# A change to a kernel

A Trainium2 kernel in raw Bass. Each change is traced through the code before it is run; then its result is given, and at the end why.

## The inputs

From the reference program:

~~~python
D_MODEL = 2048
BATCH = 1
SEQ = 512
DEPTH = 1
DN_HEADS = 8
DN_HEAD_DIM = 128
DN_WIDTH = DN_HEADS * DN_HEAD_DIM
CONV_WIDTH = 4
CHUNK = 64
DA_HEADS = 4
DA_HEAD_DIM = 128
DA_V_DIM = 2 * DA_HEAD_DIM
DA_QK_WIDTH = DA_HEADS * 2 * DA_HEAD_DIM
DA_WIDTH = DA_HEADS * DA_V_DIM
Q_BLOCK = 128
D_MIX = DN_WIDTH + DA_WIDTH
OFF_DN_QKV = 0
OFF_DN_Z = OFF_DN_QKV + 3 * DN_WIDTH
OFF_DN_B = OFF_DN_Z + DN_WIDTH
OFF_DN_A = OFF_DN_B + DN_HEADS
OFF_DA_Q = OFF_DN_A + DN_HEADS
OFF_DA_K = OFF_DA_Q + DA_QK_WIDTH
OFF_DA_V = OFF_DA_K + DA_QK_WIDTH
D_IN = OFF_DA_V + DA_WIDTH
D_FF = (((8 * D_MODEL + 2) // 3 + 255) // 256) * 256
EPS = 1e-6
kernel_name = "hymba_gdn_diffattn_alibi_swiglu"
_drawn_inputs = setup_inputs
def setup_inputs(seed: int = 0) -> dict:
    key = jax.random.key(seed)
    ks = jax.random.split(key, 20)
    f32 = jnp.float32
    L = DEPTH
    def nrm(k, shape, scale):
        return jax.random.normal(k, shape, f32) * scale
    dt = jnp.exp(jax.random.uniform(ks[5], (L, DN_HEADS), f32, math.log(1e-3), math.log(1e-1)))
    return {
        "x": nrm(ks[0], (BATCH, SEQ, D_MODEL), 1.0),
        "attn_norm_w": 1.0 + nrm(ks[1], (L, D_MODEL), 0.02),
        "w_in": nrm(ks[2], (L, D_MODEL, D_IN), D_MODEL ** -0.5),
        "conv_w": nrm(ks[3], (L, CONV_WIDTH, 3 * DN_WIDTH), CONV_WIDTH ** -0.5),
        "a_log": jnp.log(jax.random.uniform(ks[4], (L, DN_HEADS), f32, 1.0, 16.0)),
        "dt_bias": dt + jnp.log(-jnp.expm1(-dt)),
        "dn_norm_w": 1.0 + nrm(ks[6], (L, DN_HEAD_DIM), 0.02),
        "lam_q1": nrm(ks[7], (L, DA_HEAD_DIM), 0.1),
        "lam_k1": nrm(ks[8], (L, DA_HEAD_DIM), 0.1),
        "lam_q2": nrm(ks[9], (L, DA_HEAD_DIM), 0.1),
        "lam_k2": nrm(ks[10], (L, DA_HEAD_DIM), 0.1),
        "da_norm_w": 1.0 + nrm(ks[11], (L, DA_V_DIM), 0.02),
        "w_out": nrm(ks[12], (L, D_MIX, D_MODEL), D_MIX ** -0.5),
        "ffn_norm_w": 1.0 + nrm(ks[13], (L, D_MODEL), 0.02),
        "w_gate": nrm(ks[14], (L, D_MODEL, D_FF), D_MODEL ** -0.5),
        "w_up": nrm(ks[15], (L, D_MODEL, D_FF), D_MODEL ** -0.5),
        "w_down": nrm(ks[16], (L, D_FF, D_MODEL), D_FF ** -0.5),
        "final_norm_w": 1.0 + nrm(ks[17], (D_MODEL,), 0.02),
    }
def setup_inputs(seed=0):
    import zlib
    import numpy as np
    out = dict(_drawn_inputs(seed))
    spreads = {}
    factors = {'dn_norm_w': 7.511,
     'lam_k1': 3.54,
     'lam_q2': 3.453,
     'da_norm_w': 5.502,
     'ffn_norm_w': 4.393,
     'final_norm_w': 2.827}
    for name, (base, spread) in spreads.items():
        noise = np.random.default_rng([zlib.crc32(name.encode()), seed]).standard_normal(out[name].shape)
        drawn = base * np.exp(spread * noise) if base else spread * noise
        out[name] = __import__('jax').numpy.asarray(drawn.astype(out[name].dtype))
    for name, factor in factors.items():
        out[name] = (out[name] * factor).astype(out[name].dtype)
    return out
~~~

## The kernel

This version passes the check below. Parts that the changes do not touch are left out, as marked.

~~~python
import math
from contextlib import ExitStack
import concourse.bass as bass
from concourse import mybir
F32 = mybir.dt.float32
F32R = mybir.dt.float32r
ACT = mybir.ActivationFunctionType
ALU = mybir.AluOpType
AX = mybir.AxisListType
P = 128
T = 512
D = 2048
TB = T // P
KT = D // P
DN_HEADS, DA_HEADS = 8, 4
TAPS = 4
D_FF = 5632
# ... lines 18 to 23 left out
EPS = 1e-6
# ... lines 25 to 28 left out
SLOTS = 4
LEAD = 3
CHUNKS = 4
FF_GROUPS = D_FF // (4 * P)
U_HEADS = 1
U_ATT = U_HEADS + 4 * DN_HEADS
U_OUT = U_ATT + 6 * DA_HEADS
# ... lines 36 to 45 left out
DN_DVE = (["k", "q", "columns", "gaps", "gap_end", "decay_mask", "decay_beta", "m", "a",
# ... lines 47 to 53 stand in the diff
AT_ACT = (["v0", "v1"] + [f"exp{i}" for i in range(8)] + [f"p{k}" for k in range(TB)]
          + ["square0", "square1", "log", "rstd"])
AT_DVE = (["bias"] + [s for i in range(8) for s in (f"score{i}", f"max{i}")] + ["rsum", "rsum_lam"]
          + [s for q in range(TB) for s in (f"p_low{q}", f"p{q}")] + ["o0", "o1"])
PT_OFF = [sum(TB - i for i in range(k)) * P for k in range(TB)]
# ... lines 59 to 66 left out
def build(nc, x, attn_norm_w, w_in, conv_w, a_log, dt_bias, dn_norm_w, lam_q1, lam_k1, lam_q2, lam_k2,
          da_norm_w, w_out, ffn_norm_w, w_gate, w_up, w_down, final_norm_w, out):
    stack = ExitStack()
    def sb(name, shape, dt=F32, where=stack):
        return where.enter_context(nc.sbuf_tensor(name, shape, dt))
    def sem(name):
        return stack.enter_context(nc.semaphore(name))
    with stack:
        bank = [stack.enter_context(nc.psum_tensor(f"bank{i}", [P, 512], F32)) for i in range(8)]
# ... lines 76 to 78 left out
        h_high = sb("h_high", [P, KT, T], F32R)
        h_low = sb("h_low", [P, KT, T], F32R)
        x1 = sb("x1", [P, TB, D])
        mix = x1[:].rearrange("p t (k n) -> p (t k) n", n=T)
        ident = sb("ident", [P, P])
        ones = sb("ones", [P, P])
        part_sq = sb("part_sq", [P, TB, 4])
        ones_r = sb("ones_r", [P, P], F32R)
        small = sb("small", [P, 64])
        conv_rows = sb("conv_rows", [P, P])
        conv_t = sb("conv_t", [P, TAPS, 3, DN_HEADS])
# ... lines 90 to 96 left out
        sum_sq = small[:, 0:4]
        rstd_log = small[:, 4:8]
        rstd = small[:, 8:12]
# ... lines 100 to 124 left out
        level_m, mxs = sq, rs[:, 1, :]
        k_tiles = lambda view, a: view[:, a:a + 2, :]
        qk_sq = k_tiles(mix, 8)
        q_dec, k_dec, bv, m_t = (mix[:, k, :] for k in range(10, 14))
# ... lines 129 to 133 left out
        xi, yi = d("xi", [P, T]), d("yi", [P, T])
# ... lines 135 to 155 left out
        w_row = sb("w_row", [P, D], where=norms)
# ... lines 157 to 162 stand in the diff
        norms.enter_context(ffn)
        hid_high = sb("hid_high", [P, 4, T], F32R, where=ffn)
# ... lines 165 to 170 stand in the diff
        w_high_ready = sem("w_high_ready")
        w_low_ready = sem("w_low_ready")
        chunks_done = sem("chunks_done")
        x_landed = [sem(f"x_landed{t}") for t in range(TB)]
        row_landed = sem("row_landed")
        params_landed = sem("params_landed")
        const_step = sem("const_step")
        dve_const = sem("dve_const")
        norm_sq = sem("norm_sq")
        norm_log = sem("norm_log")
        norm_rstd = sem("norm_rstd")
        norm_sum = sem("norm_sum")
        norm_scaled = sem("norm_scaled")
        norm_diag = sem("norm_diag")
        out_scaled_act = sem("out_scaled_act")
        out_scaled = sem("out_scaled")
        norm_turned = sem("norm_turned")
        norm_high = sem("norm_high")
        norm_low = sem("norm_low")
# ... lines 190 to 193 left out
        param_turned = sem("param_turned")
        conv_ready = sem("conv_ready")
# ... lines 196 to 211 left out
        dn_pe, dn_act, dn_dve, dn_pool = sem("dn_pe"), sem("dn_act"), sem("dn_dve"), sem("dn_pool")
        at_pe, at_act, at_dve = sem("at_pe"), sem("at_act"), sem("at_dve")
        mix_high = sem("mix_high")
        mix_low = sem("mix_low")
        out_added = sem("out_added")
# ... lines 217 to 220 left out
        stored = sem("stored")
# ... lines 222 to 225 left out
            return {"q": 0, "k": DN_WIDTH, "v": 2 * DN_WIDTH, "z": OFF_Z}[kind] + head * P
# ... lines 227 to 232 stand in the diff
            base, i, per = span
            return scale * (base + j) + plus + i * (per * scale)
        def last_halves(span, j):
            return isinstance(span[1], int) and count(span, j + LEAD) >= HALVES
        def half_done(eng, span, j):
            eng.wait_ge(chunks_done, count(span, j + 1, CHUNKS))
        def chunk_done(eng, span, j, c):
            eng.wait_ge(chunks_done, count(span, j, CHUNKS, c + 1))
        S_HEADS = lambda h: (2 * U_HEADS, h, 8)
# ... lines 242 to 247 stand in the diff
        PARAMS = 16 * 10
        by_chunk = lambda t: t.rearrange("p (c i) -> p c i", c=TB)
        @block.sync
        def _(sp):
# ... lines 252 to 259 stand in the diff
                return view[:, :, bass.ds(col, P)]
            def load_head(h):
                for j, kind in enumerate("qkvz"):
# ... lines 263 to 272 left out
                load(u + 1, 1 - U_FF % 2, columns(up_v, n * (4 * P) + fb * P))
# ... lines 274 to 279 stand in the diff
                load_head(h)
            with sp.Fori(0, DA_HEADS) as n:
# ... lines 282 to 287 left out
            with sp.Fori(1, FF_GROUPS) as n:
# ... lines 289 to 291 left out
                for fb in range(1, 4):
# ... lines 293 to 303 stand in the diff
            def const(ins):
# ... lines 305 to 331 left out
            def squares(h):
# ... lines 333 to 337 left out
                pool.tensor_tensor(qk_low[:], qk_sq, qk_high[:].bitcast(F32), ALU.subtract).then_inc(qk_low_ready, 1)
            def head_levels(h):
                pool.wait_ge(dn_dve, after(DN_DVE, h, "m"))
                pool.tensor_tensor(by_chunk(level_m[:, 0, :]), by_chunk(m_t), mask(0), ALU.mult).then_inc(dn_pool, 1)
# ... lines 342 to 348 stand in the diff
                        pool.wait_ge(dn_pool, after(DN_POOL, h, "y0"))
                    pool.tensor_tensor(by_chunk(level_m[:, l % 2, :]), by_chunk(m_t), mask(l), ALU.mult
# ... lines 351 to 355 left out
            head_levels(DN_HEADS - 1)
# ... lines 357 to 375 stand in the diff
                act.dma_start(da_w[:, e:e + 1], da_norm_w[0, e * P:(e + 1) * P].rearrange("(c a) -> c a", a=1)
# ... lines 377 to 414 stand in the diff
            act.wait_ge(lam_step, 4)
            A(lam_exp, lam_dot, ACT.Exp).then_inc(lam_act, 1)
            act.wait_ge(params_landed, PARAMS)
            A(rate, alog_col, ACT.Exp).then_inc(lam_act, 1)
# ... lines 419 to 453 left out
            def dn(gap, h):
# ... lines 455 to 460 left out
                if gap == 2:
                    dve("gaps")
                    A(decay[:], decay[:], ACT.Exp).then_inc(dn_act, 1)
                    dve("gap_end")
                    A(q_dec, bank[4][:], ACT.Exp).then_inc(dn_act, 1)
                    A(ends[:, 1, :], ends[:, 0, :], ACT.Exp).then_inc(dn_act, 1)
# ... lines 467 to 473 stand in the diff
                        A(v_new[:, c % 2, :], bank[6][:, c * P:(c + 1) * P], ACT.Copy).then_inc(dn_act, 1)
                if gap == 29:
                    pe("o3")
                    A(sq[:, 0, :], bank[3][:], ACT.Square).then_inc(dn_act, 1)
# ... lines 478 to 512 left out
            def att(gap, n):
                def pe(name):
                    act.wait_ge(at_pe, after(AT_PE, n, name))
                if gap == 0:
                    for e in range(2):
                        pe(f"v_turn{e}")
                        A(v_tok[:, :, e * P:(e + 1) * P], bank[2 + e][:].rearrange("p (b c) -> p b c", b=TB), ACT.Copy
                          ).then_inc(at_act, 1)
                for i, (m, qb) in enumerate(SC):
                    if gap == 2 + 2 * i:
                        act.wait_ge(at_dve, after(AT_DVE, n, f"max{i}"))
                        e = ex[:, m, ex_block(qb)]
                        A(e, e, ACT.Exp, bias=neg_max[:, i:i + 1], accum_out=row_sum[:, i:i + 1]).then_inc(at_act, 1)
                for k in range(TB):
                    if gap == 22 + 2 * k:
                        pe(f"p_turn{k}")
                        w = (TB - k) * P
                        A(p_t[:, PT_OFF[k]:PT_OFF[k] + w], bank[2 + k % 2][:, 0:w], ACT.Copy).then_inc(at_act, 1)
                if gap == 31:
                    for e in range(2):
                        pe(f"pv{e}")
                        A(att_sq[:, e, :], bank[4 + e][:], ACT.Square).then_inc(at_act, 1)
                if gap == 33:
                    pe("squares")
                    A(att_rs[:, 0, :], bank[2][:], ACT.Ln, scale=1.0 / (2 * P), bias=EPS).then_inc(at_act, 1)
                    act.wait_ge(at_act, after(AT_ACT, n, "log"))
                    A(att_rs[:, 1, :], att_rs[:, 0, :], ACT.Exp, scale=-0.5).then_inc(at_act, 1)
            def head_window(h, before):
                span = S_HEADS(h)
                for gap in range(8 * CHUNKS):
                    if gap % CHUNKS == 0:
                        high(span, gap // CHUNKS)
# ... lines 545 to 551 stand in the diff
                        if gap == 3:
                            z_out(before)
# ... lines 554 to 591 left out
            with act.Fori(1, DA_HEADS) as n:
                att_window(n, n - 1)
# ... lines 594 to 621 stand in the diff
                    act.wait_ge(hid_ready, 4 * n + fb - 1)
                A(gate_act[:, fb % 2, :], bank[2 + 2 * (fb % 2)][:], ACT.Silu).then_inc(gate_ready, 1)
            def hidden_high(n, fb):
                act.wait_ge(hid_ready, 4 * n + fb + 1)
                A(hid_high[:, fb, :], hidden[:, fb % 2, :], ACT.Copy).then_inc(hid_high_ready, 1)
# ... lines 627 to 648 left out
                        hidden_high(n, (j - 12) // 4)
# ... lines 650 to 664 stand in the diff
            def low(span, j):
                if last_halves(span, j):
                    return
                s = span[0] + j + LEAD
                dve.wait_ge(w_high_ready, count(span, j + LEAD + 1))
                V.tensor_tensor(w_low[:, s % SLOTS, :], raw[:, (s // 2) % 2, (s % 2) * HALF:(s % 2 + 1) * HALF],
                                w_high[:, s % SLOTS, :].bitcast(F32), ALU.subtract).then_inc(w_low_ready, 1)
# ... lines 672 to 677 left out
            def times_row(r, t, cols_of):
                V.tensor_tensor(xn[:, t, cols_of], x1[:, t, cols_of], w_row[:, cols_of], ALU.mult).then_inc(norm_scaled, 1)
            def diagonals(r, pair):
# ... lines 681 to 689 stand in the diff
                    for g in range(4):
                        dve.wait_ge(norm_high, 16 * r + 4 * t + g + 1)
                        at = (slice(None), slice(4 * g, 4 * g + 4), slice(t * P, (t + 1) * P))
# ... lines 693 to 705 left out
            for i in range(2):
                V.tensor_tensor(lam_v[:, 2 * i, :], lam_v[:, 2 * i, :], lam_v[:, 2 * i + 1, :], ALU.mult).then_inc(lam_step, 1)
                dve.wait_ge(lam_step, 2 * i + 1)
                V.tensor_reduce(lam_dot[:, i:i + 1], lam_v[:, 2 * i, :], AX.X, ALU.add).then_inc(lam_step, 1)
            dve.wait_ge(lam_act, 1)
# ... lines 711 to 718 stand in the diff
                if isinstance(h, int):
                    dve.wait_ge(conv_ready, 1)
# ... lines 721 to 777 left out
            def dn(gap, h):
# ... lines 779 to 827 left out
                for l in range(1, 7):
                    if gap == 6 + 2 * l:
                        if l < 6:
                            pe(f"xmx{l}")
                            V.tensor_tensor(xi[:], xi[:], bank[4][:], ALU.subtract).then_inc(dn_dve, 1)
                        if l < 5:
                            own(f"x{l}")
# ... lines 835 to 841 stand in the diff
                        pe(f"ks{c}")
                        V.scalar_tensor_tensor(out=resid[:], in0=bank[2][:, at], scalar=nbg_col[:, c:c + 1], in1=bv[:, at],
                                               op0=ALU.mult, op1=ALU.add).then_inc(dn_dve, 1)
# ... lines 845 to 858 left out
            def att(gap, n):
# ... lines 860 to 891 left out
                if gap == 33:
                    act("rstd")
                    for e in range(2):
                        if isinstance(n, int):
                            to = att_o[:, e, :]
                        else:
                            to = mix[:, bass.ds(2 * n + DN_HEADS + e, 1), :].rearrange("p a n -> p (a n)")
                        V.scalar_tensor_tensor(out=to, in0=bank[4 + e][:], scalar=da_w[:, e:e + 1],
                                               in1=att_rs[:, 1, :], op0=ALU.mult, op1=ALU.mult).then_inc(at_dve, 1)
# ... lines 901 to 914 stand in the diff
                    if gap % CHUNKS == 1:
                        low(span, gap // CHUNKS)
# ... lines 917 to 923 left out
            def att_window(n, before):
                span = S_ATT(n)
                for gap in range(12 * CHUNKS):
# ... lines 927 to 931 left out
                    if gap % CHUNKS == 1:
                        low(span, gap // CHUNKS)
# ... lines 934 to 954 stand in the diff
                        V.tensor_tensor(h_low[:, KT - 2 + e, :], att_o[:, e, :], h_high[:, KT - 2 + e, :].bitcast(F32),
# ... lines 956 to 974 stand in the diff
                V.tensor_tensor(hidden[:, fb % 2, :], gate_act[:, fb % 2, :], bank[3 + 2 * (fb % 2)][:], ALU.mult
# ... lines 976 to 1002 left out
            half_done(dve, S_END, -1)
            product(FF_GROUPS - 1, 3)
# ... lines 1005 to 1031 stand in the diff
            def turn(out_ap, in_ap, n=P):
                return nc.tensor.transpose(out_ap, in_ap, ident[0:n, 0:n])
            def three(out_ap, stat, mov, start, stop):
                M(out_ap, stat[0], mov[0], start=start, stop=False, skip_group_check=True)
                M(out_ap, stat[0], mov[1], start=False, stop=False, skip_group_check=True)
                return M(out_ap, stat[1], mov[0], start=False, stop=stop, skip_group_check=True)
# ... lines 1038 to 1041 left out
            def column_chunk(span, j, c, b, part):
# ... lines 1043 to 1045 left out
                for kk in (2 * c, 2 * c + 1):
                    k = 8 * part + kk
# ... lines 1048 to 1069 stand in the diff
                            at = slice((4 * g + k) * P, (4 * g + k + 1) * P)
# ... lines 1071 to 1079 stand in the diff
                    column_chunk((0, 0, 4), j, c, 0, j)
            def gates_turned():
                pe.wait_ge(ba_dve, 6)
                for i, rows in enumerate((gates, betas)):
                    for c in range(TB):
                        last = turn(bank[2][:, (4 * i + c) * 16:(4 * i + c + 1) * 16], rows[:, c * P:(c + 1) * P], 16)
# ... lines 1086 to 1094 left out
            def dn(gap, h):
# ... lines 1096 to 1099 left out
                def pool(name):
                    pe.wait_ge(dn_pool, after(DN_POOL, h, name))
                def chunks(b, stat, mov):
                    for c in range(TB):
# ... lines 1104 to 1109 stand in the diff
                    last.then_inc(dn_pe, 1)
                if gap == 0:
                    pe.wait_ge(rows_picked, 2 * h + 1)
                    M(bank[4][:], ones_r[0:48, :], picked[:, 0, :], start=True, stop=True).then_inc(dn_pe, 1)
# ... lines 1114 to 1124 left out
                if gap == 4:
                    dve("gap_end")
                    act("decay_start")
# ... lines 1128 to 1139 stand in the diff
                            dve("k_dec")
                        else:
# ... lines 1142 to 1149 stand in the diff
                        dve(f"s{c - 1}")
                        M(bank[2][:, at], kT[:, at], state[:], start=True, stop=True).then_inc(dn_pe, 1)
# ... lines 1152 to 1222 left out
            def head_window(h, before):
                span = S_HEADS(h)
                for gap in range(8 * CHUNKS):
                    j, c = divmod(gap, CHUNKS)
                    if gap % 8 == 0:
# ... lines 1228 to 1233 stand in the diff
                        dn(gap, before)
# ... lines 1235 to 1261 left out
            h_parts = (h_high, h_low)
            pe.wait_ge(att_pre_ready, 6 * DA_HEADS)
            for gap in range(16 * CHUNKS):
                j, t = divmod(gap, CHUNKS)
                if j < 4 and t == 0:
# ... lines 1267 to 1282 stand in the diff
                    pe.wait_ge(hid_ready, 4 * n + fb - 1)
# ... lines 1284 to 1292 stand in the diff
                        row_chunk(span, j0 + j, t, (hid_high, hid_low), 2 * (j % 2), j % 2 == 0, j % 2 == 1)
            for fb in range(4):
                pair(S_FF0, 4 * fb, 0, fb)
            with pe.Fori(1, FF_GROUPS) as n:
                pair(S_FF(n), 0, n, 0)
# ... lines 1298 to 1304 stand in the diff
def kernel(**inputs):
# ... lines 1306 to 1319 left out
~~~

## The check

Each version is built for the chip and then run in the instruction-level simulator with its race detector on. The run must end, and the outputs must be finite and agree with the reference within bounds. A version can fail by a data race, a semaphore race, a deadlock, NaN or inf, wrong values, a read of memory that it has not written, or a refusal by the build. The simulator fills memory that was never written with NaN and refuses most reads of bytes that still belong to an earlier tile. The race detector takes semaphore waits and drains, with what follows from them, as order. Queue order serves between TensorE's matmuls and transposes, except in the row-tile case below; on another engine it does not order a compute instruction's write after an earlier compute instruction's read, whatever the distance. It also counts as data races, when nothing orders them, two engines on one PSUM bank and 32-partition quadrant, reads included; two matmuls from different row tiles of one tiling mode into one bank and quadrant; and two Pool instructions in which different Q7 cores both read or both write the same 16 partitions, the cores being counted from each operand's start partition. A wait on an engine's compute instruction covers its earlier compute instructions. Most reads of SBUF or PSUM bytes last written under another tensor's name are refused, padding included.

## Change 1, to the kernel above

~~~diff
--- before.py
+++ after.py
@@ -47,7 +47,7 @@
            "bv", "k_dec", "chunk_decay", "q_dec", "x0"]
           + [s for l in range(1, 6) for s in (f"x{l}", f"y{l}")] + ["y6"]
           + ["s0"] + [s for c in (1, 2) for s in (f"r{c}", f"s{c}")] + ["r3", "o_scaled", "o"])
-DN_POOL = ["level0", "y0"] + [f"level{l}" for l in range(1, 7)]
+DN_POOL = ["level0", "y0"] + [f"level{l}" for l in range(1, 6)]
 SC = [(m, qb) for m in range(2) for qb in range(TB)]
 AT_PE = (["v_turn0", "v_turn1"] + [f"score{i}" for i in range(8)] + [f"p_turn{k}" for k in range(TB)]
          + ["pv0", "pv1", "squares"])
@@ -157,6 +157,7 @@
         turning = ExitStack()
         norms.enter_context(turning)
         xn = sb("xn", [P, TB, D], where=turning)
+        squares_out = sb("squares_out", [P, T], where=turning)
         diag = sb("diag", [P, TB, P], where=turning)
         turning.close()
         ffn = ExitStack()
@@ -165,6 +166,7 @@
         hid_low = sb("hid_low", [P, 4, T], F32R, where=ffn)
         gate_act = sb("gate_act", [P, 2, T], where=ffn)
         hidden = sb("hidden", [P, 2, T], where=ffn)
+        last_squares = sb("last_squares", [P, T], where=ffn)
         ffn.close()
         norms.close()
         raw_landed = [sem("raw_landed0"), sem("raw_landed1")]
@@ -227,6 +229,9 @@
         def att_column(u, head):
             return (OFF_V, OFF_V + P, OFF_Q, OFF_K, OFF_Q + P, OFF_K + P)[u] + head * 2 * P
         OUT_BANKS = (0, 1, 6, 7)
+        PAIR = (slice(0, 2), slice(2, 4))
+        ADDED_END = 32 + 16 * (FF_GROUPS - 1)
+        END_BANKS = (OUT_BANKS[0:2], OUT_BANKS[2:4])
         NORM_BANKS = ((2, 3, 4, 5), OUT_BANKS)
         block = stack.enter_context(nc.Block())
         def count(span, j, scale=1, plus=0):
@@ -242,6 +247,7 @@
         S_ATT = lambda n: (2 * U_ATT, n, 12)
         S_OUT0 = (2 * U_OUT, 0, 4)
         S_OUT1 = lambda g: (2 * U_OUT + 16, g, 4)
+        S_OUT1_LAST = (2 * U_OUT + 28, 0, 4)
         S_FF0 = (2 * U_FF, 0, 24)
         S_FF = lambda n: (2 * U_FF + 16 - 24, n, 24)
         S_END = (HALVES - 8, 0, 8)
@@ -252,8 +258,6 @@
             def load(u, slot, src, blocks=KT):
                 if not isinstance(u, int) or u >= 2:
                     sp.wait_ge(w_low_ready, 2 * u - 2)
-                else:
-                    sp.wait_ge(x_landed[2 + u], 16)
                 sp.dma_start(raw[:, slot, :].rearrange("p (k n) -> p k n", k=blocks), src
                              ).then_inc(raw_landed[slot], 16)
             def columns(view, col):
@@ -274,6 +278,10 @@
             def load_down(u, n):
                 for c in range(4):
                     load(u + c, (U_FF + c) % 2, down_v[:, bass.ds(n * 4, 4), c * T:(c + 1) * T], 4)
+            for t in range(TB):
+                sp.dma_start(x1[:, t, :], x[0, t * P:(t + 1) * P, :]).then_inc(x_landed[t], 16)
+                if t == 1:
+                    sp.dma_start(w_row[:], attn_norm_w[0:1, :].to_broadcast([P, D])).then_inc(row_landed, 16)
             load(0, 0, columns(in_v, OFF_B))
             load_head(0)
             with sp.Fori(1, DN_HEADS) as h:
@@ -293,11 +301,11 @@
                     load_pair(u + 4 + 2 * fb, n, fb)
             load_down(UNITS - 4, FF_GROUPS - 1)
             for t in range(TB):
-                if t < 2:
-                    sp.wait_ge(out_scaled_act, t + 1)
-                sp.wait_ge(out_scaled, (1, 2, 4, 6)[t])
-                sp.dma_start(out[0, t * P:(t + 1) * P, :], x1[:, t, :]).then_inc(stored, 16)
-            sp.wait_ge(stored, 16 * TB)
+                for i, scaled in enumerate((out_scaled_act, out_scaled)):
+                    sp.wait_ge(scaled, t + 1)
+                    at = slice(i * (D // 2), (i + 1) * (D // 2))
+                    sp.dma_start(out[0, t * P:(t + 1) * P, at], x1[:, t, at]).then_inc(stored, 16)
+            sp.wait_ge(stored, 2 * 16 * TB)
         @block.gpsimd
         def _(pool):
             steps = [0]
@@ -342,7 +350,7 @@
                 pool.wait_ge(dn_pool, after(DN_POOL, h, "level0"))
                 pool.tensor_tensor(by_chunk(yi[:]), ident[:].rearrange("p (c i) -> p c i", c=1).to_broadcast([P, TB, P]),
                                    by_chunk(level_m[:, 0, :]), ALU.subtract).then_inc(dn_pool, 1)
-                for l in range(1, 7):
+                for l in range(1, 6):
                     if l >= 3:
                         pool.wait_ge(dn_pe, after(DN_PE, h, f"mx{l - 2}"))
                     if l == 2:
@@ -357,19 +365,45 @@
         @block.scalar
         def _(act):
             A = nc.scalar.activation
-            def high(span, j):
+            def high(span, j, by_block=False):
                 if last_halves(span, j):
                     return
                 s = span[0] + j + LEAD
                 act.wait_ge(raw_landed[(s // 2) % 2], 16 * (s // 4 + 1) + span[1] * (span[2] * 4))
-                if not isinstance(span[1], int) or s >= SLOTS:
+                if by_block:
+                    act.wait_ge(chunks_done, CHUNKS * span[0] + CHUNKS * 3 + (j + LEAD - SLOTS) + 1)
+                elif not isinstance(span[1], int) or s >= SLOTS:
                     half_done(act, span, j + LEAD - SLOTS)
                 A(w_high[:, s % SLOTS, :], raw[:, (s // 2) % 2, (s % 2) * HALF:(s % 2 + 1) * HALF], ACT.Copy
                   ).then_inc(w_high_ready, 1)
-            for t in range(TB):
-                act.dma_start(x1[:, t, :], x[0, t * P:(t + 1) * P, :]).then_inc(x_landed[t], 16)
-                if t == 0:
-                    act.dma_start(w_row[:], attn_norm_w[0:1, :].to_broadcast([P, D])).then_inc(row_landed, 16)
+            def rstds(r, i, two):
+                if r == 0:
+                    act.wait_ge(norm_sq, 2 * i + 2)
+                else:
+                    act.wait_ge(norm_sum, 2 * (r - 1) + i + 1)
+                if r > 0:
+                    act.wait_ge(norm_diag, 4 * r)
+                A(rstd_log[:, two], sum_sq[:, two], ACT.Ln, scale=1.0 / D, bias=EPS).then_inc(norm_log, 1)
+                act.wait_ge(norm_log, 2 * r + i + 1)
+                A(rstd[:, two], rstd_log[:, two], ACT.Exp, scale=-0.5).then_inc(norm_rstd, 1)
+            def high_parts(r):
+                for t in range(TB):
+                    for g in range(4):
+                        act.wait_ge(norm_turned, 16 * r + 4 * t + g + 1)
+                        A(h_high[:, 4 * g:4 * g + 4, t * P:(t + 1) * P],
+                          bank[NORM_BANKS[t % 2][g]][:].rearrange("p (k i) -> p k i", k=4), ACT.Copy).then_inc(norm_high, 1)
+            def group_square(to, t, g, added, squared):
+                act.wait_ge(out_added, added)
+                act.wait_ge(norm_sq, squared)
+                A(to[:], x1[:, t, bass.ds(g * T, T)], ACT.Square, accum_out=part_sq[:, t, bass.ds(g, 1)]
+                  ).then_inc(norm_sq, 1)
+            act.wait_ge(dve_const, 2)
+            for pair in range(2):
+                for t in (2 * pair, 2 * pair + 1):
+                    act.wait_ge(x_landed[t], 16)
+                    A(h_low[:, 4 * t:4 * t + 4, :].rearrange("p k n -> p (k n)"), x1[:, t, :], ACT.Square,
+                      accum_out=sum_sq[:, t:t + 1]).then_inc(norm_sq, 1)
+                rstds(0, pair, PAIR[pair])
             act.dma_start(conv_rows[0:TAPS * 24, :], conv_w[0].rearrange("t (b c) -> (t b) c", c=P)).then_inc(params_landed, 16)
             act.dma_start(dn_w[:], dn_norm_w[0].rearrange("(c a) -> c a", a=1)).then_inc(params_landed, 16)
             for e in range(2):
@@ -377,38 +411,8 @@
                               ).then_inc(params_landed, 16)
             for i, v in enumerate((lam_q1, lam_k1, lam_q2, lam_k2)):
                 act.dma_start(lam_v[:, i, :], v[0:1, :].to_broadcast([P, P])).then_inc(params_landed, 16)
-            act.wait_ge(dve_const, 2)
             act.dma_start(dt_col[8:16, :], dt_bias[0].rearrange("(c a) -> c a", a=1)).then_inc(params_landed, 16)
             act.dma_start(alog_col[8:16, :], a_log[0].rearrange("(c a) -> c a", a=1)).then_inc(params_landed, 16)
-            def rstds(r, pair):
-                two = slice(2 * pair, 2 * pair + 2)
-                if r == 0:
-                    act.wait_ge(norm_sq, 2 * pair + 2)
-                else:
-                    act.wait_ge(norm_sum, 2 * r - 1 + pair)
-                if r > 0:
-                    act.wait_ge(norm_diag, 4 * r)
-                A(rstd_log[:, two], sum_sq[:, two], ACT.Ln, scale=1.0 / D, bias=EPS).then_inc(norm_log, 1)
-                act.wait_ge(norm_log, 2 * r + pair + 1)
-                A(rstd[:, two], rstd_log[:, two], ACT.Exp, scale=-0.5).then_inc(norm_rstd, 1)
-            def high_parts(r):
-                for t in range(TB):
-                    for g in range(4):
-                        act.wait_ge(norm_turned, 16 * r + 4 * t + g + 1)
-                        A(h_high[:, 4 * g:4 * g + 4, t * P:(t + 1) * P],
-                          bank[NORM_BANKS[t % 2][g]][:].rearrange("p (k i) -> p k i", k=4), ACT.Copy).then_inc(norm_high, 1)
-            def group_square(r, t, g, added):
-                act.wait_ge(out_added, added + t + 1)
-                if not isinstance(g, int) or r > 1 or g > 0:
-                    act.wait_ge(norm_sq, TB + 16 * (r - 1) + 4 * g + t - 3)
-                A(bank[2 + t][:], x1[:, t, bass.ds(g * T, T)], ACT.Square, accum_out=part_sq[:, t, bass.ds(g, 1)]
-                  ).then_inc(norm_sq, 1)
-            for pair in range(2):
-                for t in (2 * pair, 2 * pair + 1):
-                    act.wait_ge(x_landed[t], 16)
-                    A(h_low[:, 4 * t:4 * t + 4, :].rearrange("p k n -> p (k n)"), x1[:, t, :], ACT.Square,
-                      accum_out=sum_sq[:, t:t + 1]).then_inc(norm_sq, 1)
-                rstds(0, pair)
             high_parts(0)
             for j in range(-LEAD, 0):
                 high((0, 0, 4), j)
@@ -467,7 +471,10 @@
                 for l in range(1, 7):
                     if gap == 5 + 2 * l:
                         pe(f"mx{l}")
-                        A(mxs, bank[3][:], ACT.Copy).then_inc(dn_act, 1)
+                        if l < 6:
+                            A(mxs, bank[3][:], ACT.Copy).then_inc(dn_act, 1)
+                        else:
+                            A(mxs[64:P, 0:T // 2], bank[3][0:64, 0:T // 2], ACT.Copy).then_inc(dn_act, 1)
                 for c in range(TB):
                     if gap == 19 + 3 * c:
                         pe(f"vn{c}")
@@ -545,7 +552,7 @@
                     if before is None:
                         if gap == 0:
                             gates_beta()
-                        if gap == 4:
+                        if gap == 13:
                             gate_columns()
                     else:
                         dn(gap, before)
@@ -594,28 +601,40 @@
             half_done(act, S_OUT0, -1)
             att_out(DA_HEADS - 1, 5)
             act.wait_ge(at_dve, all_done(AT_DVE, DA_HEADS - 1))
-            for k in range(0, KT - 2, 2):
+            def mix_split(k):
                 A(h_high[:, k:k + 2, :], mix[:, k:k + 2, :], ACT.Copy).then_inc(mix_high, 1)
-            act.wait_ge(mix_low, 7)
-            for t in range(TB):
-                act.dma_start(x1[:, t, :], x[0, t * P:(t + 1) * P, :]).then_inc(x_landed[t], 16)
+            mix_split(0)
+            mix_split(2)
             for gap in range(16 * CHUNKS):
                 if gap % CHUNKS == 0:
                     high(S_OUT0, gap // CHUNKS)
                 att(gap, DA_HEADS - 1)
+                if gap < 5:
+                    mix_split(4 + 2 * gap)
+                if gap == 6:
+                    act.wait_ge(mix_low, 7)
+                    for t in range(TB):
+                        act.dma_start(x1[:, t, :], x[0, t * P:(t + 1) * P, :]).then_inc(x_landed[t], 16)
                 if gap == 35:
                     for e in range(2):
                         act.wait_ge(at_dve, after(AT_DVE, DA_HEADS - 1, f"o{e}"))
                         A(h_high[:, KT - 2 + e, :], att_o[:, e, :], ACT.Copy).then_inc(mix_high, 1)
             act.wait_ge(at_dve, all_done(AT_DVE, DA_HEADS))
             act.dma_start(w_row[:], ffn_norm_w[0:1, :].to_broadcast([P, D])).then_inc(row_landed, 16)
-            with act.Fori(0, 4) as g:
+            with act.Fori(0, 3) as g:
                 for j in range(4):
                     high(S_OUT1(g), j)
                 for t in range(TB):
-                    group_square(1, t, g, 4 * g + 16)
-            for pair in range(2):
-                rstds(1, pair)
+                    group_square(squares_out, t, g, 4 * g + 16 + t + 1, TB + 4 * g + t)
+            high(S_OUT1_LAST, 0)
+            for t in range(TB):
+                if t == 3:
+                    for j in (1, 2):
+                        high(S_OUT1_LAST, j, by_block=True)
+                group_square(squares_out, t, 3, 28 + t + 1, TB + 12 + t)
+                if t % 2 == 1:
+                    rstds(1, t // 2, PAIR[t // 2])
+            high(S_OUT1_LAST, 3, by_block=True)
             high_parts(1)
             def gate_out(n, fb):
                 if not isinstance(n, int) or 4 * n + fb >= 2:
@@ -650,15 +669,17 @@
             hidden_high(FF_GROUPS - 1, 3)
             for j in range(8):
                 high(S_END, j)
-                if j % 2 == 1:
+                if j in (1, 3):
                     for t in range(TB):
-                        group_square(2, t, j // 2, 32 + 16 * (FF_GROUPS - 1) + 4 * (j // 2))
-            for pair in range(2):
-                rstds(2, pair)
-            for t in range(2):
-                act.wait_ge(norm_rstd, 5)
-                act.wait_ge(norm_scaled, TB + 16 + 12)
-                A(x1[:, t, 0:D - T], x1[:, t, 0:D - T], ACT.Copy, scale=rstd[:, t:t + 1]).then_inc(out_scaled_act, 1)
+                        group_square(last_squares, t, j // 2, ADDED_END + 4 * (j // 2) + t + 1,
+                                     TB + 16 + 4 * (j // 2) + t)
+            for t in range(TB):
+                for c in (2, 3):
+                    group_square(last_squares, t, c, ADDED_END + 8 + 2 * t + c - 1, TB + 16 + 8 + 2 * t + c - 2)
+                rstds(2, t, slice(t, t + 1))
+                act.wait_ge(norm_rstd, 4 + t + 1)
+                act.wait_ge(norm_scaled, TB + 16 + 8)
+                A(x1[:, t, 0:D // 2], x1[:, t, 0:D // 2], ACT.Copy, scale=rstd[:, t:t + 1]).then_inc(out_scaled_act, 1)
         @block.vector
         def _(dve):
             V = nc.vector
@@ -681,9 +702,8 @@
                 dve.wait_ge(norm_rstd, 2 * r + pair + 1)
                 for t in (2 * pair, 2 * pair + 1):
                     V.tensor_scalar(diag[:, t, :], ident[:], rstd[:, t:t + 1], None, ALU.mult).then_inc(norm_diag, 1)
-            def sums(r, pair, n):
+            def sums(two, n):
                 dve.wait_ge(norm_sq, n)
-                two = slice(2 * pair, 2 * pair + 2)
                 V.tensor_reduce(sum_sq[:, two], part_sq[:, two, :], AX.X, ALU.add).then_inc(norm_sum, 1)
             def low_parts(r):
                 for t in range(TB):
@@ -711,8 +731,6 @@
             V.scalar_tensor_tensor(out=lam, in0=lam_exp[:, 0:1], scalar=LAM_INIT, in1=lam_exp[:, 1:2],
                                    op0=ALU.add, op1=ALU.subtract).then_inc(lam_step, 1)
             V.tensor_scalar(da_w[:], da_w[:], 1.0 - LAM_INIT, None, ALU.mult).then_inc(lam_step, 1)
-            dve.wait_ge(param_turned, 1)
-            V.tensor_copy(conv_t[:].rearrange("p t j h -> p (t j h)"), bank[7][:, 0:TAPS * 24]).then_inc(conv_ready, 1)
             low((0, 0, 4), 0)
             low((0, 0, 4), 1)
             def pick_taps(h):
@@ -835,7 +853,12 @@
                             V.transpose(yi[:], xi[:]).then_inc(dn_dve, 1)
                         else:
                             pe(f"xmx_turn{l}")
-                            V.tensor_tensor(yi[:], yi[:], bank[5][:], ALU.subtract).then_inc(dn_dve, 1)
+                            if l == 5:
+                                to, turned = yi[:], bank[5][:]
+                            else:
+                                to = by_chunk(yi[0:64, :])[:, :, 64:P]
+                                turned = by_chunk(bank[5][0:64, 0:T // 2])
+                            V.tensor_tensor(to, to, turned, ALU.subtract).then_inc(dn_dve, 1)
                 for c in range(TB):
                     at = slice(c * P, (c + 1) * P)
                     if gap == 18 + 3 * c and c > 0:
@@ -901,14 +924,18 @@
             def head_window(h, before):
                 span = S_HEADS(h)
                 for gap in range(8 * CHUNKS):
-                    if gap == 0:
+                    if gap == 6 and before is None:
+                        dve.wait_ge(param_turned, 1)
+                        V.tensor_copy(conv_t[:].rearrange("p t j h -> p (t j h)"), bank[7][:, 0:TAPS * 24]
+                                      ).then_inc(conv_ready, 1)
+                    if gap == 6:
                         pick_taps(h)
                     if gap == 24:
                         pick_rows(h, before)
                     if before is None:
                         if gap == 0:
                             gates_beta()
-                        if gap == 4:
+                        if gap == 13:
                             gate_columns()
                     else:
                         dn(gap, before)
@@ -934,21 +961,25 @@
             att_window(0, None)
             with dve.Fori(1, DA_HEADS) as n:
                 att_window(n, n - 1)
-            for k in range(0, KT - 2, 2):
+            def mix_split(k):
                 dve.wait_ge(mix_high, k // 2 + 1)
                 V.tensor_tensor(h_low[:, k:k + 2, :], mix[:, k:k + 2, :], h_high[:, k:k + 2, :].bitcast(F32),
                                 ALU.subtract).then_inc(mix_low, 1)
-            def add_block(span, j, t, cols_of, x_loaded=False):
+            mix_split(0)
+            mix_split(2)
+            def add_block(span, j, t, cols_of, x_loaded=False, c=None, b=None):
                 if x_loaded:
                     dve.wait_ge(x_landed[t], 32)
-                chunk_done(dve, span, j, t)
+                chunk_done(dve, span, j, t if c is None else c)
                 at = x1[:, t, cols_of]
-                V.tensor_tensor(at, at, bank[OUT_BANKS[t]][:], ALU.add).then_inc(out_added, 1)
+                V.tensor_tensor(at, at, bank[OUT_BANKS[t] if b is None else b][:], ALU.add).then_inc(out_added, 1)
             for gap in range(16 * CHUNKS):
                 j = gap // CHUNKS
                 if gap % CHUNKS == 0:
                     low(S_OUT0, j)
                 att(gap, DA_HEADS - 1)
+                if gap < 5:
+                    mix_split(4 + 2 * gap)
                 if gap == 35:
                     for e in range(2):
                         dve.wait_ge(mix_high, 8 + e)
@@ -956,19 +987,28 @@
                                         ALU.subtract).then_inc(mix_low, 1)
                 if j % 4 == 3:
                     add_block(S_OUT0, j, gap % CHUNKS, slice(j // 4 * T, (j // 4 + 1) * T), x_loaded=True)
-            with dve.Fori(0, 4) as g:
+            def out_times_row(g, t):
+                dve.wait_ge(row_landed, 32)
+                dve.wait_ge(out_added, 4 * g + 16 + t + 1)
+                times_row(1, t, bass.ds(g * T, T))
+            with dve.Fori(0, 3) as g:
                 for j in range(4):
                     low(S_OUT1(g), j)
                 for t in range(TB):
                     add_block(S_OUT1(g), 3, t, bass.ds(g * T, T))
                 for t in range(TB):
-                    dve.wait_ge(row_landed, 32)
-                    dve.wait_ge(out_added, 4 * g + 16 + t + 1)
-                    times_row(1, t, bass.ds(g * T, T))
-            for pair in range(2):
-                sums(1, pair, 4 + 12 + 2 * pair + 2)
-            for pair in range(2):
-                diagonals(1, pair)
+                    out_times_row(g, t)
+            low(S_OUT1_LAST, 0)
+            for t in range(TB):
+                if t == 3:
+                    for j in (1, 2):
+                        low(S_OUT1_LAST, j)
+                add_block(S_OUT1_LAST, t, t, slice(D - T, D), c=3)
+                out_times_row(3, t)
+                if t % 2 == 1:
+                    sums(PAIR[t // 2], TB + 12 + t + 1)
+                    diagonals(1, t // 2)
+            low(S_OUT1_LAST, 3)
             low_parts(1)
             def product(n, fb):
                 dve.wait_ge(gate_ready, 4 * n + fb + 1)
@@ -1005,27 +1045,28 @@
             hidden_low(FF_GROUPS - 1, 3)
             for j in range(8):
                 low(S_END, j)
-                if j % 2 == 1:
+                if j in (1, 3):
                     for t in range(TB):
                         add_block(S_END, j, t, slice(j // 2 * T, (j // 2 + 1) * T))
-                    if j == 1:
-                        dve.wait_ge(row_landed, 48)
-                if j % 2 == 0 and j > 0:
+                if j in (2, 4):
+                    dve.wait_ge(row_landed, 48)
                     c = j // 2 - 1
                     for t in range(TB):
                         dve.wait_ge(norm_sq, TB + 16 + 4 * c + t + 1)
                         at = slice(c * T, (c + 1) * T)
                         V.tensor_tensor(x1[:, t, at], x1[:, t, at], w_row[:, at], ALU.mult).then_inc(norm_scaled, 1)
-            for pair in range(2):
-                sums(2, pair, TB + 16 + 12 + 2 * pair + 2)
-            for t in range(TB):
-                dve.wait_ge(norm_rstd, 2 * 2 + t // 2 + 1)
-                at = slice(D - T, D)
+            def scale_block(t):
+                dve.wait_ge(norm_rstd, 4 + t + 1)
+                at = slice(D // 2, D)
                 V.scalar_tensor_tensor(out=x1[:, t, at], in0=x1[:, t, at], scalar=rstd[:, t:t + 1], in1=w_row[:, at],
                                        op0=ALU.mult, op1=ALU.mult).then_inc(out_scaled, 1)
-                if t >= 2:
-                    V.tensor_scalar(x1[:, t, 0:D - T], x1[:, t, 0:D - T], rstd[:, t:t + 1], None, ALU.mult
-                                    ).then_inc(out_scaled, 1)
+            for t in range(TB):
+                add_block(S_END, 4 + t, t, slice(2 * T, 3 * T), c=1, b=END_BANKS[t % 2][0])
+                if t > 0:
+                    scale_block(t - 1)
+                add_block(S_END, 4 + t, t, slice(3 * T, D), c=3, b=END_BANKS[t % 2][1])
+                sums(slice(t, t + 1), TB + 16 + 8 + 2 * t + 2)
+            scale_block(TB - 1)
         @block.tensor
         def _(pe):
             M = nc.tensor.matmul
@@ -1048,22 +1089,24 @@
                     last = three(bank[b][:], weights(slot, slice(kk * P, (kk + 1) * P)), (h_high[:, k, :], h_low[:, k, :]),
                                  k == 0, k == KT - 1)
                 last.then_inc(chunks_done, 1)
-            def row_chunk(span, j, t, acts, k0, start, stop):
+            def row_chunk(span, j, t, acts, k0, start, stop, b=None):
                 slot = (span[0] + j) % SLOTS
                 if t == 0:
                     half_ready(span, j)
                 for kk in range(2):
-                    last = three(bank[OUT_BANKS[t]][:], tuple(a[:, k0 + kk, t * P:(t + 1) * P] for a in acts),
+                    last = three(bank[OUT_BANKS[t] if b is None else b][:], tuple(a[:, k0 + kk, t * P:(t + 1) * P] for a in acts),
                                  weights(slot, slice(kk * T, (kk + 1) * T)), start and kk == 0, stop and kk == 1)
                 last.then_inc(chunks_done, 1)
             pe.wait_ge(const_step, CONSTS)
             pe.wait_ge(dve_const, 3)
             def norm(r, scaled):
                 for t in range(TB):
-                    pe.wait_ge(norm_scaled, scaled if r else t + 1)
+                    pe.wait_ge(norm_scaled, scaled + t + 1)
                     pe.wait_ge(norm_diag, TB * r + t + 1)
                     for g in range(4):
                         b = NORM_BANKS[t % 2][g]
+                        if r == 1 and t == 1 and g == 0:
+                            pe.wait_ge(out_added, 32)
                         if t >= 2:
                             pe.wait_ge(norm_low, 16 * r + 4 * (t - 2) + g + 1)
                         for k in range(4):
@@ -1071,9 +1114,6 @@
                             last = M(bank[b][:, k * P:(k + 1) * P], xn[:, t, at], diag[:, t, :], start=True, stop=True)
                         last.then_inc(norm_turned, 1)
             norm(0, 0)
-            pe.wait_ge(params_landed, PARAMS)
-            pe.wait_ge(norm_low, 16)
-            turn(bank[7][:, 0:TAPS * 24], conv_rows[0:TAPS * 24, :], TAPS * 24).then_inc(param_turned, 1)
             pe.wait_ge(norm_low, 16)
             for j in range(2):
                 for c in range(CHUNKS):
@@ -1104,6 +1144,10 @@
                         at = slice(c * P, (c + 1) * P)
                         last = M(bank[b][:, at], stat[:, at], mov[:, at], start=True, stop=True)
                     last.then_inc(dn_pe, 1)
+                def halves(b, stat, mov):
+                    for c in range(TB):
+                        last = M(bank[b][0:64, c * 64:(c + 1) * 64], stat(c), mov(c), start=True, stop=True)
+                    last.then_inc(dn_pe, 1)
                 def turns(b, src):
                     for c in range(TB):
                         last = turn(bank[b][:, c * P:(c + 1) * P], src[:, c * P:(c + 1) * P])
@@ -1128,12 +1172,16 @@
                     turns(4, kT[:])
                 for l in range(1, 7):
                     if gap == 5 + 2 * l:
-                        pool(f"level{l}")
+                        if l < 6:
+                            pool(f"level{l}")
                         if l == 1:
                             dve("x0")
                         else:
                             dve(f"x{l - 1}")
-                        chunks(3, level_m[:, l % 2, :], xi[:])
+                        if l < 6:
+                            chunks(3, level_m[:, l % 2, :], xi[:])
+                        else:
+                            halves(3, lambda c: m_t[:, c * P + 64:(c + 1) * P], lambda c: xi[:, c * P:c * P + 64])
                     if gap == 6 + 2 * l:
                         act(f"mx{l}")
                         if l == 1:
@@ -1142,8 +1190,10 @@
                             dve(f"y{l - 1}")
                         if l < 6:
                             chunks(4, yi[:], mxs)
-                        if l > 4:
+                        if l == 5:
                             chunks(5, mxs, yi[:])
+                        if l == 6:
+                            halves(5, lambda c: mxs[:, c * 64:(c + 1) * 64], lambda c: yi[:, c * P + 64:(c + 1) * P])
                 for c in range(TB):
                     at = slice(c * P, (c + 1) * P)
                     if gap == 18 + 3 * c and c > 0:
@@ -1228,6 +1278,9 @@
                         head_unit_ready(h, gap // 8)
                     column_chunk(span, j, c, (U_HEADS + j // 2) % 2, j % 2)
                     if before is None:
+                        if gap == 2:
+                            pe.wait_ge(params_landed, PARAMS)
+                            turn(bank[7][:, 0:TAPS * 24], conv_rows[0:TAPS * 24, :], TAPS * 24).then_inc(param_turned, 1)
                         if gap == 12:
                             gates_turned()
                     else:
@@ -1267,16 +1320,23 @@
                     pe.wait_ge(mix_low, j + 1)
                 if j % 4 == 0 and j > 0:
                     pe.wait_ge(out_added, j - 4 + t + 1)
+                if gap == 0:
+                    att(gap, DA_HEADS - 1)
                 row_chunk(S_OUT0, j, t, h_parts, 2 * (j % 4), j % 4 == 0, j % 4 == 3)
-                att(gap, DA_HEADS - 1)
+                if gap > 0:
+                    att(gap, DA_HEADS - 1)
             pe.wait_ge(mix_low, 9)
-            with pe.Fori(0, 4) as g:
+            with pe.Fori(0, 3) as g:
                 for j in range(4):
                     for t in range(TB):
                         if j == 0:
                             pe.wait_ge(out_added, 4 * g + 12 + t + 1)
                         row_chunk(S_OUT1(g), j, t, h_parts, 8 + 2 * j, j == 0, j == 3)
-            norm(1, TB + 16)
+            for t in range(TB):
+                pe.wait_ge(out_added, 24 + t + 1)
+                for j in range(4):
+                    row_chunk(S_OUT1_LAST, j, t, h_parts, 8 + 2 * j, j == 0, j == 3)
+            norm(1, TB + 12)
             pe.wait_ge(norm_low, 32)
             def pair(span, j0, n, fb):
                 if not isinstance(n, int) or 4 * n + fb >= 2:
@@ -1284,9 +1344,9 @@
                 for j in range(4):
                     for c in range(CHUNKS):
                         column_chunk(span, j0 + j, c, 2 + 2 * (fb % 2) + j // 2, j % 2)
-            def down(span, j0, n, added):
+            def down(span, j0, n, added, halves=8):
                 pe.wait_ge(hid_low_ready, 4 * n + 4)
-                for j in range(8):
+                for j in range(halves):
                     for t in range(TB):
                         if j % 2 == 0:
                             pe.wait_ge(out_added, added + 4 * (j // 2) - 4 + t + 1)
@@ -1298,7 +1358,12 @@
                 down(S_FF(n), 4, n - 1, 16 * n + 16)
                 for fb in range(1, 4):
                     pair(S_FF(n), 8 + 4 * fb, n, fb)
-            down(S_END, 0, FF_GROUPS - 1, 32 + 16 * (FF_GROUPS - 1))
+            down(S_END, 0, FF_GROUPS - 1, ADDED_END, halves=4)
+            for t in range(TB):
+                pe.wait_ge(out_added, ADDED_END + (4 + 2, 8, 8 + 2, 8 + 4)[t])
+                for j in range(4, 8):
+                    row_chunk(S_END, j, t, (hid_high, hid_low), 2 * (j % 2), j % 2 == 0, j % 2 == 1,
+                              b=END_BANKS[t % 2][j // 2 - 2])
     return nc
 _INS = ["x", "attn_norm_w", "w_in", "conv_w", "a_log", "dt_bias", "dn_norm_w", "lam_q1", "lam_k1", "lam_q2", "lam_k2",
         "da_norm_w", "w_out", "ffn_norm_w", "w_gate", "w_up", "w_down", "final_norm_w"]
~~~

### Trace

1. Hunks in order.
- `DN_POOL` loses `level6`.
- `squares_out` (2 KiB) goes between `xn` and `diag`; `last_squares` joins `ffn`.
- Constants `PAIR`, `ADDED_END`, `END_BANKS` and `S_OUT1_LAST` are added.
- SP loads x and `w_row`, and `load` drops its `x_landed` wait.
- Stores become two halves per t.
- Pool runs levels 1 to 5.
- ACT: `high` gains `by_block`; `rstds` and `group_square` are re-indexed; the squares precede the parameter DMAs.
- The `mx6` copy is a quarter block moved to partitions 64-127.
- `gate_columns` moves to gap 13, `pick_taps` to gap 6, and the conv turn to PE gap 2.
- `mix_split` is spread over gaps 0-4.
- The last output group and the last two down column blocks run t-major.

2. Level 6 algebra. `halves(3, m_t[:, c*P+64:...], xi[:, c*P:c*P+64])` gives [M21 M22] times the left columns of X. X after x5 is block diagonal in 64s, so this is M21·X11, 64 by 64, at `bank[3][0:64, c*64:...]`. ACT puts it at `mxs[64:P, c*64:...]`. `halves(5, ...)` contracts all 128 partitions, and rows 0-63 of `mxs` still hold mx5. Does that spoil the result? Those rows meet `yi[0:64, 64:P]` of each chunk, the block that only level 6 fills. From y1 to y4, `yi` comes from the 32-block transpose of `xi`, zero there; y5 subtracts products with exact zeros there. Finite times zero closes it. The result X11ᵀM21ᵀX22ᵀ belongs at rows 0-63, columns 64-127, exactly `to`. Bank columns 0-255 split into four 64s match `turned`.

3. Level 6 order. PE waits `x5` for `xi`. `m_t` was complete before Pool's level0, and earlier pool waits cover that. Bank 3's old reader mx5 is covered by PE's `act("mx5")` at gap 16. ACT overwrites `mxs` after `pe("mx6")`, which covers the earlier xmx_turn5 read. Bank 5 is reused after `dve("y5")`. The next head's `m` write follows later PE work of that head. Pool increments seven times (level0, y0, five levels), the new list length. Partition starts 0 and 64 with 64 partitions suit ACT and DVE; the second DVE input is the only PSUM one. A left-out wait naming level6 cannot be seen.

4. Start. SP increments each `x_landed[t]` by 16 and `row_landed` by 16. Raw slots 0 and 1 have no earlier user, so the dropped wait leaves no hazard. ACT waits `dve_const` 2 before both the accumulations and the dt/alog DMAs. Ten parameter DMAs still total 160.

5. Conv turn. PE reached head 0 after `norm_low` 16, so bank 7 is evacuated. Gap 2 waits PARAMS, whose DMAs ACT issued before `high_parts(0)`. DVE gap 6 waits `param_turned`, increments `conv_ready`, then runs `pick_taps`. Unit q ends only at gap 7, so its convolution needs the taps later. Does the move to gap 6 overwrite taps in use? The previous head's v ended at gap 23 of its window; the exact tap readers are left out. `gate_columns` at gap 13 follows PE's `gates_turned` at gap 12; `pick_rows` stays at 24.

6. Mix. Two splits precede the loop and five (4, 6, 8, 10, 12) fall in gaps 0-4, making 7 increments. ACT gap 6 waits `mix_low` 7, which covers DVE's reads and, through `mix_high`, ACT's, before x overwrites `x1`. Deadlock? PE gap 0 runs `att` before the row chunk; gap 4 needs `mix_low` 2, from before the loop; gap 8 needs 3, from DVE gap 0, which needs only ACT gap 0 and the v turns. Gap 12 needs 4, from gap 1. The first x add is at gap 12, after ACT's gap 6, whose waits are on scores that PE issues without more of `mix_low`. No cycle appears.

7. Output groups 0-2. `norm_sq` starts at 4; `group_square` waits 4+4g+t, every earlier write to `squares_out`. Its first write waits `out_added` 17 and follows `at_dve` all done, which settles the aliased attention bytes. The buffer is never read.

8. Last output group. PE waits 24+t+1, the g=2 add of that bank. Chunks complete four per t; `add_block(..., t, t, ..., c=3)` waits base+4t+4. Weights: `high(LAST, 1, by_block)` refills half 0's slot after base+13, the t=3 read of half 0; j=2 waits 14 and j=3 waits 15. Half 3 comes from `high(LAST, 0)`. FF0's j=0 then waits for all 16. DVE's lows at t=3 wait for ACT's highs, which precede ACT's square for t=3, so no mutual wait forms.

9. Norm 1. Sums wait 18 and 20; squares reach 18 and 20 at t=1 and t=3. `rstds` waits `norm_sum` 1 and 2; diagonals wait `norm_rstd` 3 and 4. PE waits `norm_scaled` 16+t+1: 4 from round 0, 12 from g=0..2, then t's own. At t=1 the OUT banks are entered after `out_added` 32. At t=0 banks 2-5 have no square writes any more, and their attention readers are covered through `mix_low` 9.

10. Tail on PE. ADDED_END is 192. `down(..., halves=4)` leaves blocks 0 and 1. Then t=0 uses banks 0,1 after 198, covering the j=3 adds of t=0 and 1; t=1 uses 6,7 after 200; t=2 uses 0,1 after 202; t=3 uses 6,7 after 204. Adds run block 2 then block 3 for each t, so 201-202 are t=0's and 203-204 t=1's. The four halves sit in four slots, and `high` returns for j≥5, so nothing refills them while t=1..3 read. Half 7 is prepared at j=4 after half 3, before PE needs it.

11. Tail counts. DVE waits chunk +2 (c=1) and +4 (c=3) in each set of four. Squares wait 28+2t and 29+2t with `out_added` 192+9+2t and +10+2t. `sums` waits 30+2t; `norm_sum` gives 3+t, as `rstds(2, t)` asks. `norm_log` 5+t and `norm_rstd` 5+t match. `norm_scaled` reaches 4+16+8=28 before ACT scales columns 0-1023. `scale_block(t)` overwrites columns 1024-2047 only after `norm_rstd` 5+t, past ACT's square reads. DVE issues sums(t) before the next add, so ACT is never starved. `part_sq` reuse in round 2 follows `norm_sum` 2, waited on in round 1. `rstd` reuse has `norm_diag` 8.

12. Stores. Each half waits its own counter at t+1, eight stores total 128, equal to the last wait. `last_squares` lies over `xn` bytes PE finished with long before, and is only written.

13. Weighing. No fault was met. The riskiest new access is PE's full-height read of `mxs` with stale rows at level 6, closed by the zero block of `yi` and `act("mx6")`; next is the t-major slot refill, closed by base+13 to base+15. Unseen tap readers and the final `w_row` load leave some doubt. The forecast is that the version passes.

Verdict before the run: it passes the check (chance of passing: 83 in 100).

### Result

The version passed the check.

## Why change 1 passed

A near version failed with a data race:

~~~text
RaceCondition: Single-core race (core 0)
WRITE(small) without proper synchronization with prior op WRITE(small) which is DVE instruction #2, but this WRITE is only synchronized with DVE instructions through #0.
Prior Instruction I-1792 : DVE Memset out=[dt.float32@small_set:[[64, 128], [1, 64]]] mode=Const constant=0  update:S[dve_const]++1
Current Instruction I-597 : ACT Activation wait:S[x_landed0]>=16 out=[dt.float32r@h_low_set:[[8192, 128], [1, 2048]], dt.float32@small_set:[[64, 128], [1, 1]]] in=[dt.float32@x1_set:[[8192, 128], [1, 2048]], 0, 1, 0] func=ActivationFunctionType.Square  update:S[norm_sq]++1
~~~

From that version to this one (the hunks that bear on the fault; 6 others are left out):

~~~diff
--- before.py
+++ after.py
@@ -399,4 +398,5 @@
                 A(to[:], x1[:, t, bass.ds(g * T, T)], ACT.Square, accum_out=part_sq[:, t, bass.ds(g, 1)]
                   ).then_inc(norm_sq, 1)
+            act.wait_ge(dve_const, 2)
             for pair in range(2):
                 for t in (2 * pair, 2 * pair + 1):
@@ -412,5 +412,4 @@
             for i, v in enumerate((lam_q1, lam_k1, lam_q2, lam_k2)):
                 act.dma_start(lam_v[:, i, :], v[0:1, :].to_broadcast([P, P])).then_inc(params_landed, 16)
-            act.wait_ge(dve_const, 2)
             act.dma_start(dt_col[8:16, :], dt_bias[0].rearrange("(c a) -> c a", a=1)).then_inc(params_landed, 16)
             act.dma_start(alog_col[8:16, :], a_log[0].rearrange("(c a) -> c a", a=1)).then_inc(params_landed, 16)
~~~

The place most easily broken is the start of the ACT queue. The change moves the x squares ahead of the parameter DMAs, and each square writes its `accum_out=sum_sq[:, t:t + 1]`, a slice of `small`. DVE clears `small` with a Memset at start-up. ACT and DVE are separate streams, so only a semaphore orders these two writes. `act.wait_ge(dve_const, 2)` now stands directly before the squares loop and does so.

The near version left that wait behind the lam DMAs, just before the `dt_col` load and so after the squares. Its message names the pair. I-1792 is the DVE Memset on `small_set`, which raises `dve_const`. I-597 is the ACT Square, waiting only on `x_landed0`, writing one column of `small_set` and ordered with DVE "only ... through #0". Waiting for x says nothing of the Memset.

In the kernel before the change the same wait preceded the squares, with the x DMAs ahead of it. The rule comes from the message, and the architecture page agrees: engines synchronize only through semaphores. On a chip a late Memset could zero a sum of squares; not run. The near diff's six other hunks are left out; the two printed ones account for the pair that the message names.

The trace in hindsight. Step 4 decided it: "ACT waits `dve_const` 2 before both the accumulations and the dt/alog DMAs" is the line whose misplacement failed the near version, though the step does not name the Memset of `small`. Recounted and right: `ADDED_END` 192, waits 198, 200, 202 and 204, `norm_scaled` 28, store total 128, seven Pool increments.

Step 5 left the tap readers open and said so. Step 3 left open a wait naming `level6`. Step 6 leans on the gaps of PE's scores, and step 4 on the placement of `raw`, both in left-out lines, without saying so. The pass settles these for the simulator, along with the final `w_row` load that step 13 doubted. Step 13 ranked the stale `mxs` rows as riskiest; the near run's fault lay at step 4's place.

To carry over. When work is moved earlier on an engine's queue, check that every semaphore wait it relied on moves with it, including waits that guard a small accumulator output which another engine initialises.
